# A change to a kernel

A Trainium2 kernel in raw Bass. Each change is traced through the code before it is run; then its result is given, and at the end why.

## The inputs

From the reference program:

~~~python
D_MODEL = 1024
BATCH = 1
SEQ = 512
DEPTH = 2
N_MIXERS = 2
SSM_GROUP = 16
SSM_GROUPS = D_MODEL // SSM_GROUP
SSM_STATE = 64
CONV_WIDTH = 3
FFN_HIDDEN = ((8 * D_MODEL + 3 * 256 - 1) // (3 * 256)) * 256
N_SSM_LAYERS = (DEPTH + 1) // 2
N_CONV_LAYERS = DEPTH // 2
RMS_EPS = 1e-6
DT_MIN = 1e-3
DT_MAX = 1e-1
N_ATTN_LAYERS = (DEPTH + 1) // 2
N_HGRN_LAYERS = DEPTH // 2
ATTN_HEAD_DIM = 64
ATTN_HEADS = D_MODEL // ATTN_HEAD_DIM
DILATED_PATTERNS = ((128, 1), (512, 4), (2048, 16))
N_GROUPS = len(DILATED_PATTERNS)
ROPE_THETA = 10000.0
HGRN_EXPAND = 128
HGRN_HEADS = D_MODEL // HGRN_EXPAND
HGRN_DK = HGRN_EXPAND
HGRN_DV = D_MODEL // HGRN_HEADS
HGRN_CHUNK = 64
D_FF = 4 * D_MODEL
LN_EPS = 1e-5
DEEPNORM_ALPHA = (2 * DEPTH) ** 0.25
DEEPNORM_BETA = (8 * DEPTH) ** -0.25
F32 = jnp.float32
_drawn_inputs = setup_inputs
def setup_inputs(seed=0):
    out = dict(first_inputs(seed))
    for name, value in second_inputs(seed + 1).items():
        if name != "x":
            out[name + "_2"] = value
    return out
def setup_inputs(seed=0):
    import zlib
    import numpy as np
    out = dict(_drawn_inputs(seed))
    spreads = {}
    factors = {'norm1_g': 4.498,
     'norm2_g': 6.319,
     'b_ada': 2.91,
     'ssm_a_re': 64.0,
     'ssm_a_im': 47.384,
     'ssm_log_step': 55.64,
     'ssm_b_re': 64.0,
     'ssm_b_im': 64.0,
     'ssm_c_re': 64.0,
     'ssm_c_im': 64.0,
     'final_g': 2.819,
     'hgrn_norm_g_2': 24.077,
     'lb_logits_2': 8.0}
    for name, (base, spread) in spreads.items():
        noise = np.random.default_rng([zlib.crc32(name.encode()), seed]).standard_normal(out[name].shape)
        drawn = base * np.exp(spread * noise) if base else spread * noise
        out[name] = __import__('jax').numpy.asarray(drawn.astype(out[name].dtype))
    for name, factor in factors.items():
        out[name] = (out[name] * factor).astype(out[name].dtype)
    return out
~~~

## The kernel

This version passes the check below. Parts that the changes do not touch are left out, as marked.

~~~python
# ... lines 1 to 3 stand in the diff
from concourse import mybir
from concourse.alu_op_type import AluOpType as ALU
F32 = mybir.dt.float32
F32R = mybir.dt.float32r
BF16 = mybir.dt.bfloat16
I32 = mybir.dt.int32
ACT = mybir.ActivationFunctionType
AX = mybir.AxisListType
P = 128
D = 1024
T = 512
KT = D // P
HALF = 4 * 512
# ... lines 17 to 19 left out
CL = 8
NC_S5 = T // CL
ALPHA = 4 ** 0.25
RMS_EPS, LN_EPS = 1e-6, 1e-5
# ... lines 24 to 29 stand in the diff
P_CONVO = P_CONV + 8
P_FFN_B = P_CONVO + 2
P_ATTN = P_FFN_B + 17
P_ATTNO = P_ATTN + 24
# ... lines 34 to 37 left out
N_PAIRS = P_FFN_D + 16
def half_width(p):
# ... lines 40 to 46 stand in the diff
        return (2048, 1024)
    return (2048, 2048)
def build(nc, xT, xU, cT, adaw, bada, norms, s5a, s5bc, s5d, wstream, convw, lnp, hgn, lbl,
          rot, masks, hmask, consts, jsel, gsel, out):
    with ExitStack() as ctx:
        masks = masks.bitcast(BF16)
        def sem(name):
            return ctx.enter_context(nc.semaphore(name))
        def sb(name, shape, dt=F32, c=ctx):
            return c.enter_context(nc.sbuf_tensor(name, shape, dt))
        X = sb("X", [P, KT, T])
        Gh = sb("Gh", [P, KT, T], F32R)
        Gl = sb("Gl", [P, KT, T], F32R)
# ... lines 60 to 73 stand in the diff
        Rn = sb("Rn", [P, T])
        PS = ctx.enter_context(nc.psum_tensor("PS", [P, 8, 512], F32))
# ... lines 76 to 81 left out
        GS = sb("GS", [P, 8, P], c=s5)
        JS = sb("JS", [1, 8, P], c=s5)
# ... lines 84 to 88 left out
        PW = sb("PW", [P, 2, 6, 32], c=s5)
# ... lines 90 to 109 left out
        yv = sb("yv", [P, T], c=s5)
        yg = sb("yg", [P, T], c=s5)
# ... lines 112 to 132 stand in the diff
        HM = sb("HM", [P, 4, P], c=hg)
        RST = sb("RST", [P, T], c=hg)
# ... lines 135 to 149 left out
        SS = sb("SS", [P, 7, P], c=hg)
        hg.close()
        cv = ExitStack()
# ... lines 153 to 158 stand in the diff
        xu_in = sem("xu_in")
        late_in = sem("late_in")
        raw_in = [sem("raw_in0"), sem("raw_in1")]
        ada_used = sem("ada_used")
        ada2_in = [sem("ada2_in0"), sem("ada2_in1")]
        ada2_used, c2_in, c2_act = sem("ada2_used"), sem("c2_in"), sem("c2_act")
        split_h = sem("split_h")
        split_l = sem("split_l")
        acc_ready = sem("acc_ready")
        free_act = sem("free_act")
        free_dve = sem("free_dve")
# ... lines 170 to 186 left out
            def step(self, ins):
                ins.then_inc(self.s, 1)
                self.n += 1
            def sync(self):
                self.eng.wait_ge(self.s, self.n)
            def link(self, ins):
                self.step(ins)
                self.sync()
# ... lines 195 to 197 left out
        lb_diff, lb_done = sem("lb_diff"), sem("lb_done")
        hid_t = sem("hid_t")
# ... lines 200 to 206 stand in the diff
            "k1",
            "ln",
# ... lines 209 to 235 left out
        def _(sp):
# ... lines 237 to 240 left out
            sp.dma_start(X[:, :, :], xT).then_inc(x_in, 16)
            for a in range(2):
                sp.dma_start(raw[:, a, :], adaw[a]).then_inc(raw_in[a], 16)
            sp.dma_start(XU[:, :, :], xU).then_inc(xu_in, 16)
# ... lines 245 to 251 stand in the diff
                    if isinstance(p, int) and p == 0:
                        sp.wait_ge(ada_used, N_ADA_S5 - 1 + h)
                    else:
                        sp.wait_ge(split_l, 2 * p - 1 + h)
                    sp.dma_start(raw[:, h, 0:widths[h]], wstream[p][:, h * HALF:h * HALF + widths[h]]).then_inc(raw_in[h], 16)
            def load_run(first, end):
                with sp.Fori(0, end - first) as i:
                    load(first + i, half_width(first))
# ... lines 260 to 267 left out
            load_run(P_CONVO, P_FFN_B)
            load_swiglu(P_FFN_B)
# ... lines 270 to 282 stand in the diff
            sp.wait_ge(nm_x, 8 * 6)
            for dst, src in ((HM[:, :, :], hmask[:, 0:4 * P].rearrange("p (r k) -> p r k", r=4)), (RST[:, :], hmask[:, 4 * P:4 * P + T])):
                sp.dma_start(dst, src).then_inc(late_in, 16)
# ... lines 286 to 293 left out
        def _(pe):
# ... lines 295 to 379 left out
            def wait_pair(p):
                pe.wait_ge(split_l, 2 * p + 2)
                if not isinstance(p, int) or p >= 2:
                    pe.wait_ge(free_act, p - 1)
                    pe.wait_ge(free_dve, p - 1)
            def product(p, s, kt, nt, xh, xl, by_k=False, ready=None, lead=4):
                wait_pair(p)
                w = nt * P
                def one(k, m):
                    if ready is not None and m == 0:
                        ready(k)
                    c0 = (k // 4) * HALF + (k % 4) * w + m * P
                    o = PS[:, 4 * s + m, :]
                    mm(o, Wh[:, s, c0:c0 + P], xl[:, k, :], start=k == 0, stop=False)
                    mm(o, Wl[:, s, c0:c0 + P], xh[:, k, :], start=False, stop=False)
                    last = mm(o, Wh[:, s, c0:c0 + P], xh[:, k, :], start=False, stop=k == kt - 1)
                    if k == kt - 1:
                        last.then_inc(acc_ready, 1 if m < nt - 1 else 5 - nt)
                if by_k:
                    for k in range(lead):
                        for m in range(nt):
                            one(k, m)
                    for m in range(nt):
                        for k in range(lead, kt):
                            one(k, m)
                else:
                    for m in range(nt):
                        for k in range(kt):
                            one(k, m)
            def after_norm(n):
                return lambda k: pe.wait_ge(nm_l, 8 * (n - 1) + k + 1)
# ... lines 411 to 444 left out
            for j in range(3):
                product(P_SSM + j, j % 2, KT, 4, Gh, Gl, by_k=j == 0,
                        ready=(lambda k: pe.wait_ge(s5_s["gl"], k + 1)) if j == 0 else None)
            last_product(P_SSM + 3, 1, KT)
            swiglu(P_FFN_A, 1, "A")
            for j in range(8):
                product(P_CONV + j, (P_CONV + j) % 2, KT, 3, Hh, Hl, by_k=j == 0, ready=after_norm(2) if j == 0 else None)
# ... lines 452 to 522 stand in the diff
                wait_pair(p + 1)
                for r in range(4):
                    for k in range(KT):
                        c0 = (k // 4) * HALF + (k % 4) * 256
                        o = PS[:, 4 + r, 0:256]
                        tk = slice(r * P, (r + 1) * P)
                        mm(o, Hl[:, k, tk], Wh[:, 1, c0:c0 + 256], start=k == 0, stop=False)
                        mm(o, Hh[:, k, tk], Wl[:, 1, c0:c0 + 256], start=False, stop=False)
                        last = mm(o, Hh[:, k, tk], Wh[:, 1, c0:c0 + 256], start=False, stop=k == KT - 1)
# ... lines 532 to 575 left out
        def _(act):
# ... lines 577 to 589 left out
            def rsqrt_estimate(n):
                act.wait_ge(nm_v, n + 1)
                o.link(A(nv[:, 1, :], nv[:, 2, :], ACT.Ln))
                A(Rn[:, :], nv[:, 1, :], ACT.Exp, scale=-0.5).then_inc(nm_r0, 1)
            def split(p, widths):
                s = p % 2
                for h in range(2):
# ... lines 597 to 603 stand in the diff
            def norm(n, shift=None):
# ... lines 605 to 647 left out
            split(0, half_width(0))
            for j in range(4):
# ... lines 650 to 656 stand in the diff
                for m in range(2):
                    if j:
                        act.wait_ge(hid_f, 2 * (j - 1) + m + 1)
                    act.wait_ge(acc_ready, 4 * p + 3 + m)
# ... lines 661 to 683 left out
            def down_pair(p):
                ahead(p)
                act.sem_inc(free_act, 1)
# ... lines 687 to 712 left out
            for j in range(2):
                down_pair(P_CONVO + j)
# ... lines 715 to 756 stand in the diff
                    for j in range(4):
# ... lines 758 to 821 left out
        def _(dve):
            o = Order(dve, v_ord)
            V_ = nc.vector
            TT, TS, STT = V_.tensor_tensor, V_.tensor_scalar, V_.scalar_tensor_tensor
            link, step, sync = o.link, o.step, o.sync
            def low(p, widths):
# ... lines 828 to 835 stand in the diff
            def newton(r, v, a, b):
# ... lines 837 to 841 left out
            def ada(a):
                dve.wait_ge(raw_in[a % 2], 16 * (a // 2 + 1))
                for m in range(2):
                    w = raw[:, a % 2, m * D:(m + 1) * D]
                    ins = STT(w, w, 1.0, c_act[:, :], ALU.mult, ALU.mult, accum_out=MODS[:, 2 * a + m:2 * a + m + 1])
# ... lines 847 to 1053 left out
            def add_square(n, k):
                if 1 <= k < KT - 1:
# ... lines 1056 to 1058 left out
                    TT(SQA, SQA, sq[:, k % 2, :], ALU.add).then_inc(nm_sa, 1)
            low(0, half_width(0))
            for j in range(4):
# ... lines 1062 to 1068 stand in the diff
                if j == 3:
                    dve.wait_ge(ada2_used, 8)
# ... lines 1071 to 1136 left out
            def up_swiglu(p, g0):
# ... lines 1138 to 1144 left out
                dve.sem_inc(free_dve, 1)
                for m in range(2):
# ... lines 1147 to 1154 stand in the diff
                            add_square(final, k)
                    dve.wait_ge(acc_ready, 4 * p + m + 1)
                    ins = add(m0 + m, PS[:, 4 * (p % 2) + m, :])
# ... lines 1158 to 1194 left out
            def deepnorm(first):
                if first:
                    return lambda k, ps: STT(X[:, k, :], X[:, k, :], ALPHA, ps, ALU.mult, ALU.add)
                return lambda k, ps: TT(X[:, k, :], X[:, k, :], ps, ALU.add)
# ... lines 1199 to 1214 left out
            LAST = {1: P_FFN_A - 1, 2: P_CONV - 1, 3: P_FFN_B - 1, 4: P_ATTN - 1, 5: P_FFN_C - 1, 6: P_HGRN - 1, 7: P_FFN_D - 1, 8: N_PAIRS - 1}
            norm(1, lambda k: AM[:, 1, k:k + 1], lambda k: MODS[:, 24 + k:25 + k], RMS_EPS)
            swiglu(P_FFN_A, 40, 2)
            dve.wait_ge(ada2_used, 2 * N_ADA - N_ADA_S5)
            link(TT(MODS[:, 48:96], MODS[:, 48:96], bada2[:, 24:72], ALU.add))
            for n, c0 in ((2, 56), (3, 80)):
# ... lines 1221 to 1227 stand in the diff
                p = P_CONV + j
# ... lines 1229 to 1244 left out
            for j in range(2):
                down(P_CONVO + j, 4 * j, lambda k, ps: STT(X[:, k, :], ps, MODS[:, 64 + k:65 + k], X[:, k, :], ALU.mult, ALU.add), 3)
# ... lines 1247 to 1298 stand in the diff
                ahead(p)
# ... lines 1300 to 1365 left out
        def _(pool):
            g_ = nc.gpsimd
            n = [0]
            def link(ins):
                ins.then_inc(pord, 1)
                n[0] += 1
                pool.wait_ge(pord, n[0])
            pord = sem("pool_ord")
            pool.wait_ge(s5_s["tab"], 1)
            for t in range(KT):
# ... lines 1376 to 1404 left out
                pool.sem_inc(s5_s["e"], 1)
            pool.wait_ge(s5_s["gl"], KT)
# ... lines 1407 to 1412 stand in the diff
                pool.dma_start(adab[:, a % 2, :], adaw[N_ADA_S5 + a]).then_inc(ada2_in[a % 2], 16)
def layout(x, c, norm1_g, norm2_g, w_ada, b_ada, ssm_a_re, ssm_a_im, ssm_log_step, ssm_b_re, ssm_b_im, ssm_c_re, ssm_c_im,
# ... lines 1415 to 1441 left out
    def add(w):
        k = w.shape[0] // P
        n = w.shape[1]
        w = w.reshape(k, P, n).transpose(1, 0, 2)
        blk = np.zeros((P, 2, HALF), f)
        blk[:, 0, :4 * n] = w[:, 0:4].reshape(P, -1)
        blk[:, 1, :(k - 4) * n] = w[:, 4:].reshape(P, -1)
        pairs.append(blk.reshape(P, 2 * HALF))
# ... lines 1450 to 1466 left out
        add(np.asarray(conv_w_out)[0][:, 512 * j:512 * j + 512])
# ... lines 1468 to 1475 stand in the diff
    def sq_relu(wu, wd):
# ... lines 1477 to 1483 left out
    for un in range(4):
# ... lines 1485 to 1497 left out
    ang = (np.arange(T, dtype=f)[:, None] * inv.astype(f)[None, :]).astype(f)
    cosr, sinr = np.cos(ang).astype(f).T, np.sin(ang).astype(f).T
# ... lines 1500 to 1514 stand in the diff
    h[:, 0:4 * P] = np.tile(hm, (1, 4))
    h[:, 4 * P:4 * P + T] = (np.arange(T) % 64 != 0).astype(f)[None]
# ... lines 1517 to 1529 left out
def kernel(**inputs):
# ... lines 1531 to 1535 left out
    for name in NAMES:
        arr = arrays[name]
        feed[name] = arr
        args.append(nc.dram_tensor(name, arr.shape, mybir.dt.from_np(arr.dtype), kind="ExternalInput").ap())
# ... lines 1540 to 1544 left out
~~~

## The check

Each version is built for the chip and then run in the instruction-level simulator with its race detector on. The run must end, and the outputs must be finite and agree with the reference within bounds. A version can fail by a data race, a semaphore race, a deadlock, NaN or inf, wrong values, a read of memory that it has not written, or a refusal by the build. The simulator fills memory that was never written with NaN and refuses most reads of bytes that still belong to an earlier tile.

## Change 1, to the kernel above

~~~diff
--- before.py
+++ after.py
@@ -1,3 +1,4 @@
+import itertools
 import math
 from contextlib import ExitStack
 import numpy as np
@@ -24,6 +25,7 @@
 N_ADA = 24
 N_ADA_S5 = 12
 NEG = -1.0e30
+KEY0 = (0, 0, 32, 64)
 P_SSM = 0
 P_FFN_A = P_SSM + 4
 P_CONV = P_FFN_A + 17
@@ -40,7 +42,7 @@
     if P_CONV <= p < P_CONVO:
         return (4 * 384, 4 * 384)
     if P_ATTN <= p < P_ATTNO:
-        return {0: (2048, 2048), 1: (1024, 1024), 2: (1536, 1536)}[(p - P_ATTN) % 3]
+        return (4 * 384, 4 * 384)
     if P_HGRN <= p < P_HGRNO:
         return {0: (2048, 2048), 1: (1024, 1024)}[(p - P_HGRN) % 2]
     if p in (P_FFN_A + 15, P_FFN_A + 16, P_FFN_B + 15, P_FFN_B + 16):
@@ -60,14 +62,12 @@
         raw = sb("raw", [P, 2, HALF])
         cst = sb("cst", [P, 3 * P + 4])
         ident, ones_d, ones_h = cst[:, 0:P], cst[:, P:2 * P], cst[:, 2 * P:3 * P]
-        identb = sb("identb", [P, P], BF16)
         MODS = sb("MODS", [P, 96])
         NRM = sb("NRM", [P, 5, KT])
         AM = sb("AM", [P, 4, KT])
         LNP = sb("LNP", [P, 8, KT])
         CW = sb("CW", [P, 3, KT])
         HG = sb("HG", [P, KT])
-        bada2 = sb("bada2", [P, 72])
         LB = sb("LB", [P, 4, KT])
         S5D = sb("S5D", [P, KT])
         sq = sb("sq", [P, 2, T])
@@ -112,21 +112,30 @@
         s5.close()
         Hh = sb("Hh", [P, KT, T], F32R)
         Hl = sb("Hl", [P, KT, T], F32R)
-        Wh = sb("Wh", [P, 2, 2 * HALF], F32R)
-        Wl = sb("Wl", [P, 2, 2 * HALF], F32R)
+        ws = ExitStack()
+        Wh = sb("Wh", [P, 2, 2 * HALF], F32R, c=ws)
+        Wl = sb("Wl", [P, 2, 2 * HALF], F32R, c=ws)
+        ws.close()
+        WhA, WlA, QKb = [], [], []
+        for w, name in ((WhA, "WhA"), (WlA, "WlA")):
+            for s in range(2):
+                w.append(sb(name + str(s), [P, 8 * 384], F32R))
+                QKb.append(sb(name + "_QK" + str(s), [P, 2, T]))
         tmp = sb("tmp", [P, 4, T])
         nv = sb("nv", [P, 3, T])
         mu = sb("mu", [P, T])
         SQA = nv[:, 1, :]
         at = ExitStack()
         ROT = tmp[:, 2:4, :]
-        MK0 = sb("MK0", [P, 4, 512], BF16, c=at)
-        MK1 = sb("MK1", [P, 256], BF16, c=at)
+        MK = sb("MK", [P, 4, 512], BF16, c=at)
         QK = sb("QK", [P, 6, T], c=at)
-        V = sb("V", [P, 4, 3 * P], c=at)
-        swp = mu
-        Pr = nv[:, :, :].rearrange("p a t -> p (a t)")[:, 0:768]
-        PT = nv[:, :, :].rearrange("p a t -> p (a t)")[:, 768:1536]
+        V0 = sb("V0", [P, 6, P], c=at)
+        V12 = sb("V12", [P, 4, 2 * P], c=at)
+        QKT = ([QKb[x // 2][:, x % 2, :] for x in range(6)], [QK[:, x, :] for x in range(6)])
+        swp = (mu, Rn)
+        Pr = (nv[:, 0, :], nv[:, 1, :])
+        PT = (nv[:, 2, :], sq[:, 0, :])
+        V0T = sq[:, 1, :]
         sm = sb("sm", [P, 2, 4], c=at)
         at.close()
         hg = ExitStack()
@@ -153,6 +162,7 @@
         CVb = sb("CVb", [P, 2 + T], c=cv)
         adab = sb("adab", [P, 2, HALF], c=cv)
         c_act2 = sb("c_act2", [P, D], c=cv)
+        bada2 = sb("bada2", [P, 72], c=cv)
         cv.close()
         consts_in = sem("consts_in")
         x_in = sem("x_in")
@@ -200,7 +210,37 @@
         hid_f = sem("hid_f")
         hid_h = sem("hid_h")
         hid_l = sem("hid_l")
-        at_s = {n: sem("at_" + n) for n in ("swap", "swf", "qk", "v", "s", "max", "p", "pn", "pt", "ptc", "o", "otl")}
+        at_s = {n: sem("at_" + n) for n in (
+            "swap",
+            "qf",
+            "swf",
+            "qk",
+            "v0t",
+            "v0x",
+            "v0",
+            "v",
+            "s",
+            "max",
+            "p",
+            "pn",
+            "pt",
+            "ptc",
+            "o",
+            "otl")}
+        def by_block(a, f):
+            return a[:, 256 * f:256 * f + 256].rearrange("p (b r n) -> p r b n", b=4, r=2)
+        def by_class2(a, f):
+            return a[:, 256 * f:256 * f + 256].rearrange("p (r b n) -> p r b n", r=2, b=4)
+        def w_part(w, wa, p, h, n):
+            if P_ATTN <= p < P_ATTNO:
+                return wa[p % 2][:, h * n:(h + 1) * n]
+            return w[:, p % 2, h * HALF:h * HALF + n]
+        def w_high(p, h, n):
+            return w_part(Wh, WhA, p, h, n)
+        def w_low(p, h, n):
+            return w_part(Wl, WlA, p, h, n)
+        def attn_bank(un, i):
+            return (11 * un + i) % 4
         hg_s = {n: sem("hg_" + n) for n in (
             "sf",
             "f",
@@ -245,7 +285,7 @@
             for a in range(2, N_ADA_S5):
                 sp.wait_ge(ada_used, a - 1)
                 sp.dma_start(raw[:, a % 2, :], adaw[a]).then_inc(raw_in[a % 2], 16)
-            for dst, src in ((LNP[:, :, :], lnp), (CW[:, :, :], convw), (HG[:, :], hgn), (LB[:, 0:2, :], lbl), (bada2[:, :], bada[:, 24:96])):
+            for dst, src in ((LNP[:, :, :], lnp), (CW[:, :, :], convw), (HG[:, :], hgn), (LB[:, 0:2, :], lbl)):
                 sp.dma_start(dst, src).then_inc(late_in, 16)
             def load(p, widths):
                 for h in range(2):
@@ -270,13 +310,9 @@
             load(P_ATTN, half_width(P_ATTN))
             load(P_ATTN + 1, half_width(P_ATTN + 1))
             sp.wait_ge(nm_x, 8 * 4)
-            for dst, src in ((ROT[:, :, :], rot[:, :, :]), (MK0[:, :, :], masks[:, 0:4 * 512].rearrange("p (r k) -> p r k", r=4)),
-                             (MK1[:, :], masks[:, 4 * 512:4 * 512 + 256]), (identb[:, :], masks[:, 4 * 512 + 256:4 * 512 + 384])):
+            for dst, src in ((ROT[:, :, :], rot[:, :, :]), (MK[:, :, :], masks[:, :, :])):
                 sp.dma_start(dst, src).then_inc(late_in, 16)
-            load(P_ATTN + 2, half_width(P_ATTN + 2))
-            with sp.Fori(0, 7) as i:
-                for q in range(3):
-                    load(P_ATTN + 3 + 3 * i + q, half_width(P_ATTN + q))
+            load_run(P_ATTN + 2, P_ATTNO)
             load_run(P_ATTNO, P_HGRN)
             load(P_HGRN, half_width(P_HGRN))
             load(P_HGRN + 1, half_width(P_HGRN + 1))
@@ -452,71 +488,160 @@
             product(P_CONVO, P_CONVO % 2, KT, 4, Gh, Gl, by_k=True, ready=after_hidden(HID["CV"]))
             last_product(P_CONVO + 1, 3, KT)
             swiglu(P_FFN_B, 3, "B")
-            pe.wait_ge(late_in, 16 * 9)
+            def attn_free(un, i):
+                i -= 4
+                if i < 0:
+                    un, i = un - 1, i + 11
+                if un < 0:
+                    return
+                if i < 6:
+                    pe.wait_ge(at_s["qf"], 6 * un + i + 1)
+                elif i == 6:
+                    pe.wait_ge(at_s["v0t"], 2 * un + 2)
+                elif i < 9:
+                    pe.wait_ge(at_s["v"], 2 * un + i - 6)
+                else:
+                    pe.wait_ge(at_s["v0"], 2 * un + i - 8)
+            def attn_k(p, m, bank, k):
+                c0 = k * 384 + m * P
+                o = PS[:, bank, :]
+                mm(o, WhA[p % 2][:, c0:c0 + P], Hl[:, k, :], start=k == 0, stop=False)
+                mm(o, WlA[p % 2][:, c0:c0 + P], Hh[:, k, :], start=False, stop=False)
+                return mm(o, WhA[p % 2][:, c0:c0 + P], Hh[:, k, :], start=False, stop=k == KT - 1)
+            def attn_tile(un, i):
+                p, m = P_ATTN + 3 * un + i // 3, i % 3
+                if m == 0:
+                    pe.wait_ge(split_l, 2 * p + 2)
+                attn_free(un, i)
+                for k in range(KT):
+                    last = attn_k(p, m, attn_bank(un, i), k)
+                last.then_inc(acc_ready, 2 if m == 2 and i < 6 else 1)
+            def attn_values(un, i):
+                p = P_ATTN + 3 * un + 2
+                attn_free(un, i)
+                for r in (2 * i - 14, 2 * i - 13):
+                    tk = slice(r * P, (r + 1) * P)
+                    o = PS[:, attn_bank(un, i), 256 * (r % 2):256 * (r % 2) + 256]
+                    for k in range(KT):
+                        c0 = k * 384 + P
+                        mm(o, Hl[:, k, tk], WhA[p % 2][:, c0:c0 + 256], start=k == 0, stop=False)
+                        mm(o, Hh[:, k, tk], WlA[p % 2][:, c0:c0 + 256], start=False, stop=False)
+                        last = mm(o, Hh[:, k, tk], WhA[p % 2][:, c0:c0 + 256], start=False, stop=k == KT - 1)
+                last.then_inc(acc_ready, 2 if i == 7 else 1)
+            def attn_dense(un, i):
+                if i < 7:
+                    attn_tile(un, i)
+                else:
+                    attn_values(un, i)
+            def attn_value_blocks(un):
+                pe.wait_ge(at_s["v0t"], 2 * un + 2)
+                for i, firsts in ((9, (0, 64)), (10, (32,))):
+                    attn_free(un, i)
+                    for w, n0 in enumerate(firsts):
+                        for hf in range(2):
+                            j = 2 * w + hf
+                            c0 = 256 * hf + 2 * n0
+                            last = nc.tensor.transpose(PS[:, attn_bank(un, i), j * P:(j + 1) * P], V0T[:, c0:c0 + P], ident)
+                    last.then_inc(at_s["v0x"], 1)
+            def scores(un, r):
+                if r == 0:
+                    pe.wait_ge(at_s["qk"], 6 * (un + 1))
+                    if un == 0:
+                        pe.wait_ge(late_in, 16 * 6)
+                        pe.wait_ge(free_act, P_ATTN)
+                        pe.wait_ge(free_dve, P_ATTN)
+                if un or r:
+                    pe.wait_ge(at_s["ptc"], 8 * un + 2 * r)
+                t = QKT[un % 2]
+                rows = (slice(0, 64), slice(64, 128))
+                for a in range(4):
+                    for h in range(2):
+                        k0 = t[1][rows[h]].rearrange("p (f c) -> p f c", f=2)[:, :, 2 * KEY0[a]:2 * KEY0[a] + P]
+                        mm(PS[32 * a:32 * a + 32, 4 + h, 0:256], t[0][rows[h], r * P + 32 * a:r * P + 32 * a + 32], k0, start=True, stop=True)
+                for x in (1, 2):
+                    for h in range(2):
+                        last = mm(PS[:, 4 + h, P + x * P:2 * P + x * P], t[2 * x][rows[h], r * P:(r + 1) * P], t[2 * x + 1][rows[h], r * P:(r + 1) * P],
+                                  start=True, stop=True)
+                last.then_inc(at_s["s"], 1)
+            def transposes(un, r):
+                for h in range(2):
+                    pe.wait_ge(at_s["pn"], 8 * un + 2 * r + h + 1)
+                    for j in range(4):
+                        last = nc.tensor.transpose(PS[:, 4 + h, j * P:(j + 1) * P], Pr[h][:, j * P:(j + 1) * P], ident)
+                    last.then_inc(at_s["pt"], 1)
+            def outputs(un, r):
+                if r == 0:
+                    pe.wait_ge(at_s["v"], 2 * un + 2)
+                    pe.wait_ge(at_s["v0"], 2 * un + 2)
+                    if un:
+                        pe.wait_ge(at_s["otl"], un)
+                pe.wait_ge(at_s["ptc"], 8 * un + 2 * r + 2)
+                def one(h, v, j, lo, hi, start=False, stop=False):
+                    return mm(PS[64 * h:64 * h + 64, 6, r * P + lo:r * P + hi], v[:, 64 * h:64 * h + 64], PT[h][:, j * P + lo:j * P + hi],
+                              start=start, stop=stop, skip_group_check=True)
+                for x in range(2):
+                    for h in range(2):
+                        one(h, V12[:, r, x * P:(x + 1) * P], 2 + x, 0, P, start=x == 0)
+                for w, (lo, hi) in ((0, (0, 64)), (2, (64, 96)), (1, (96, P))):
+                    for hf in range(2):
+                        for h in range(2):
+                            last = one(h, V0[:, 2 * w + hf, :], hf, lo, hi, stop=hf == 1)
+                last.then_inc(at_s["o"], 1)
             for un in range(8):
-                p = P_ATTN + 3 * un
-                product(p, p % 2, KT, 4, Hh, Hl, by_k=un == 0, ready=after_norm(4) if un == 0 else None)
-                if un:
-                    pe.wait_ge(at_s["otl"], 2 * un)
-                product(p + 1, (p + 1) % 2, KT, 2, Hh, Hl)
-                p2 = p + 2
-                s = p2 % 2
-                wait_pair(p2)
-                for r in range(4):
-                    tk = slice(r * P, (r + 1) * P)
-                    o = PS[:, 4 * s + r, 0:3 * P]
-                    for k in range(KT):
-                        c0 = (k // 4) * HALF + (k % 4) * 384
-                        mm(o, Hl[:, k, tk], Wh[:, s, c0:c0 + 384], start=k == 0, stop=False)
-                        mm(o, Hh[:, k, tk], Wl[:, s, c0:c0 + 384], start=False, stop=False)
-                        last = mm(o, Hh[:, k, tk], Wh[:, s, c0:c0 + 384], start=False, stop=k == KT - 1)
-                    last.then_inc(acc_ready, 1)
-                sb0, tb0 = 4 * (1 - s), 4 * s
-                pe.wait_ge(free_act, p2)
-                pe.wait_ge(free_dve, p2)
-                pe.wait_ge(at_s["qk"], 6 * (un + 1))
-                def scores(g):
-                    h, r = g // 4, g % 4
-                    b = sb0 + 2 * (g % 2)
-                    rows = slice(64 * h, 64 * h + 64)
-                    q = [QK[rows, 2 * x, r * P:(r + 1) * P] for x in range(3)]
-                    k = [QK[rows, 2 * x + 1, r * P:(r + 1) * P] for x in range(3)]
-                    tot = 8 * un + g
-                    if g >= 2:
-                        pe.wait_ge(at_s["p"], tot - 1)
-                    mm(PS[:, b, :], identb[:, :], MK0[:, r, :], start=True, stop=False)
-                    mm(PS[:, b, :], q[0], QK[rows, 1, :], start=False, stop=True)
-                    mm(PS[:, b + 1, 0:256], identb[:, :], MK1[:, :], start=True, stop=False, skip_group_check=True)
-                    mm(PS[:, b + 1, 0:P], q[1], k[1], start=False, stop=False, skip_group_check=True)
-                    mm(PS[:, b + 1, P:2 * P], q[2], k[2], start=False, stop=True, skip_group_check=True).then_inc(at_s["s"], 1)
-                scores(0)
-                def outputs(g):
-                    tot = 8 * un + g
-                    h, r = g // 4, g % 4
-                    pe.wait_ge(at_s["ptc"], tot + 1)
-                    for j in range(6):
-                        v = V[:, j, 64 * h:64 * h + 64] if j < 4 else V[:, r, (j - 3) * P + 64 * h:(j - 3) * P + 64 * h + 64]
-                        last = mm(PS[64 * h:64 * h + 64, tb0 + 2 + h, r * P:(r + 1) * P], v, PT[:, j * P:(j + 1) * P], start=j == 0, stop=j == 5)
-                    last.then_inc(at_s["o"], 1)
-                for g in range(8):
-                    if g < 7:
-                        scores(g + 1)
-                    if g:
-                        outputs(g - 1)
-                    tot = 8 * un + g
-                    pe.wait_ge(at_s["pn"], tot + 1)
-                    if g == 0:
-                        pe.wait_ge(at_s["v"], un + 1)
-                    if g == 0 and un:
-                        pe.wait_ge(at_s["ptc"], tot)
-                    for j in range(6):
-                        last = nc.tensor.transpose(PS[:, tb0 + j // 4, (j % 4) * P:(j % 4) * P + P], Pr[:, j * P:(j + 1) * P], ident)
-                    last.then_inc(at_s["pt"], 1)
-                outputs(7)
-            product(P_ATTNO, P_ATTNO % 2, KT, 4, Gh, Gl, by_k=True, ready=lambda k: pe.wait_ge(at_s["otl"], 2 * (k + 1)))
+                if un == 0:
+                    wait_pair(P_ATTN)
+                    ready = after_norm(4)
+                    for k in range(4):
+                        ready(k)
+                        for m in range(3):
+                            attn_k(P_ATTN, m, m, k)
+                    for m in range(3):
+                        for k in range(4, KT):
+                            if m == 0:
+                                ready(k)
+                            last = attn_k(P_ATTN, m, m, k)
+                        last.then_inc(acc_ready, 2 if m == 2 else 1)
+                    for i in range(3, 9):
+                        attn_dense(0, i)
+                else:
+                    scores(un - 1, 0)
+                    attn_dense(un, 0)
+                    for r in range(4):
+                        transposes(un - 1, r)
+                        attn_dense(un, 2 * r + 1)
+                        outputs(un - 1, r)
+                        if r < 3:
+                            scores(un - 1, r + 1)
+                        attn_dense(un, 2 * r + 2)
+                attn_value_blocks(un)
+            p = P_ATTNO
+            filler = iter([(m, k) for m in range(4) for k in range(KT - 1)])
+            def out_part(m, k):
+                c0 = (k // 4) * HALF + (k % 4) * 512 + m * P
+                o = PS[:, m, :]
+                mm(o, Wh[:, 0, c0:c0 + P], Gl[:, k, :], start=k == 0, stop=False)
+                mm(o, Wl[:, 0, c0:c0 + P], Gh[:, k, :], start=False, stop=False)
+                return mm(o, Wh[:, 0, c0:c0 + P], Gh[:, k, :], start=False, stop=k == KT - 1)
+            def fill(n):
+                for m, k in itertools.islice(filler, n):
+                    if m == 0:
+                        pe.wait_ge(at_s["otl"], k + 1)
+                    out_part(m, k)
+            scores(7, 0)
+            wait_pair(p)
+            for r in range(4):
+                fill(4)
+                transposes(7, r)
+                fill(3)
+                outputs(7, r)
+                if r < 3:
+                    scores(7, r + 1)
+            pe.wait_ge(at_s["otl"], 8)
+            for m in range(4):
+                out_part(m, KT - 1).then_inc(acc_ready, 1)
             last_product(P_ATTNO + 1, 5, KT, 0)
             sq_relu(P_FFN_C, 5, "C", 1)
-            pe.wait_ge(late_in, 16 * 11)
+            pe.wait_ge(late_in, 16 * 8)
             for un in range(4):
                 p = P_HGRN + 2 * un
                 product(p, 0, KT, 4, Hh, Hl, by_k=un == 0, ready=after_norm(6) if un == 0 else None, lead=6)
@@ -597,7 +722,7 @@
                     act.wait_ge(raw_in[h], 16 * (N_ADA_S5 // 2 + p + 1))
                     if h == 0 and p >= 2:
                         act.wait_ge(acc_ready, 4 * (p - 1))
-                    nc.scalar.copy(Wh[:, s, h * HALF:h * HALF + widths[h]], raw[:, h, 0:widths[h]]).then_inc(split_h, 1)
+                    nc.scalar.copy(w_high(p, h, widths[h]), raw[:, h, 0:widths[h]]).then_inc(split_h, 1)
             def ahead(p):
                 if p + 1 < N_PAIRS:
                     split(p + 1, half_width(p + 1))
@@ -650,7 +775,7 @@
                 p = P_SSM + j
                 ahead(p)
                 if j == 0:
-                    act.wait_ge(c2_in, 16)
+                    act.wait_ge(c2_in, 32)
                     A(c_act2[:, :], c_act2[:, :], ACT.Silu).then_inc(c2_act, 1)
                 if j:
                     squares(1, range(2 * j - 2, 2 * j))
@@ -715,42 +840,82 @@
             norm(3, lambda k: MODS[:, 72 + k:73 + k])
             swiglu(P_FFN_B)
             norm(4)
-            nsw = 0
+            def attn_swap(un, i):
+                n = 6 * un + i
+                act.wait_ge(acc_ready, 4 * (P_ATTN + 3 * un + i // 3) + i % 3 + 1)
+                if n >= 2:
+                    act.wait_ge(at_s["swf"], n - 1)
+                for a in range(4):
+                    ins = nc.scalar.copy(swp[i % 2][32 * a:32 * a + 32, :], PS[32 * (a ^ 1):32 * (a ^ 1) + 32, attn_bank(un, i), :])
+                ins.then_inc(at_s["swap"], 1)
+            def attn_exp(un, r):
+                for h in range(2):
+                    act.wait_ge(at_s["max"], 8 * un + 2 * r + h + 1)
+                    j = 2 * (r % 2) + h
+                    A(Pr[h][:, :], Pr[h][:, :], ACT.Exp, bias=sm[:, 0, j:j + 1], scale=-1.0, accum_out=sm[:, 1, j:j + 1]).then_inc(at_s["p"], 1)
+            def attn_pt(un, r):
+                for h in range(2):
+                    act.wait_ge(at_s["pt"], 8 * un + 2 * r + h + 1)
+                    if un or r:
+                        act.wait_ge(at_s["o"], 4 * un + r)
+                    nc.scalar.copy(PT[h][:, :], PS[:, 4 + h, :]).then_inc(at_s["ptc"], 1)
+            def attn_v0t(un):
+                act.wait_ge(acc_ready, 4 * (P_ATTN + 3 * un + 2) + 1)
+                if un:
+                    act.wait_ge(at_s["v0x"], 2 * un)
+                for f in range(2):
+                    nc.scalar.copy(by_block(V0T, f), by_class2(PS[:, attn_bank(un, 6), :], f)).then_inc(at_s["v0t"], 1)
+            def attn_v12(un, i):
+                act.wait_ge(acc_ready, 4 * (P_ATTN + 3 * un + 2) + i - 4)
+                if un:
+                    act.wait_ge(at_s["o"], 4 * un)
+                nc.scalar.copy(V12[:, 2 * i - 14:2 * i - 12, :].rearrange("p r e -> p (r e)"), PS[:, attn_bank(un, i), :]).then_inc(at_s["v"], 1)
+            def attn_v0(un):
+                for i, lo, hi in ((9, 0, 4), (10, 4, 6)):
+                    act.wait_ge(at_s["v0x"], 2 * un + i - 8)
+                    nc.scalar.copy(V0[:, lo:hi, :].rearrange("p j e -> p (j e)"), PS[:, attn_bank(un, i), 0:(hi - lo) * P]).then_inc(at_s["v0"], 1)
+            def split_half(p, h):
+                act.wait_ge(raw_in[h], 16 * (N_ADA_S5 // 2 + p + 1))
+                if h == 0:
+                    act.wait_ge(acc_ready, 4 * (p - 1))
+                if p == P_ATTNO:
+                    act.wait_ge(at_s["s"], 28)
+                w = half_width(p)[h]
+                nc.scalar.copy(w_high(p, h, w), raw[:, h, 0:w]).then_inc(split_h, 1)
             for un in range(8):
                 p = P_ATTN + 3 * un
-                for q in range(3):
-                    ahead(p + q)
-                    s = (p + q) % 2
-                    if q == 2:
-                        act.wait_ge(acc_ready, 4 * (p + 3))
-                        nc.scalar.copy(V[:, :, :], PS[:, 4 * s:4 * s + 4, 0:3 * P]).then_inc(at_s["v"], 1)
-                        act.wait_ge(at_s["v"], un + 1)
-                        act.sem_inc(free_act, 1)
-                        continue
-                    for m in range((4, 2)[q]):
-                        act.wait_ge(acc_ready, 4 * (p + q) + m + 1)
-                        if nsw:
-                            act.wait_ge(at_s["swf"], nsw)
-                        nsw += 1
-                        for a in range(4):
-                            ins = nc.scalar.copy(swp[32 * a:32 * a + 32, :], PS[32 * (a ^ 1):32 * (a ^ 1) + 32, 4 * s + m, :])
-                        ins.then_inc(at_s["swap"], 1)
-                    act.wait_ge(at_s["swap"], nsw)
-                    act.sem_inc(free_act, 1)
-                for g in range(8):
-                    tot = 8 * un + g
-                    act.wait_ge(at_s["max"], tot + 1)
-                    if tot:
-                        act.wait_ge(at_s["pt"], tot)
-                    b = 4 * (1 - (p + 2) % 2) + 2 * (g % 2)
-                    A(Pr[:, :], PS[:, b:b + 2, :].rearrange("p b n -> p (b n)")[:, 0:768], ACT.Exp, bias=sm[:, 0, g % 4:g % 4 + 1],
-                      scale=0.125, accum_out=sm[:, 1, g % 4:g % 4 + 1]).then_inc(at_s["p"], 1)
-                    act.wait_ge(at_s["pt"], tot + 1)
-                    if tot:
-                        act.wait_ge(at_s["o"], tot)
-                    nc.scalar.copy(PT[:, :], PS[:, 4 * ((p + 2) % 2):4 * ((p + 2) % 2) + 2, :].rearrange("p b n -> p (b n)")[:, 0:768]).then_inc(at_s["ptc"], 1)
-            for j in range(2):
-                down_pair(P_ATTNO + j)
+                for i in range(9):
+                    if i == 0:
+                        if un:
+                            attn_v12(un - 1, 8)
+                            attn_v0(un - 1)
+                            act.sem_inc(free_act, 3)
+                    elif i < 7:
+                        attn_swap(un, i - 1)
+                    elif i == 7:
+                        attn_v0t(un)
+                    else:
+                        attn_v12(un, 7)
+                    if un and i % 2 == 0 and i < 8:
+                        attn_exp(un - 1, i // 2)
+                    if un and i % 2 == 1:
+                        attn_pt(un - 1, i // 2)
+                    if i % 3 < 2:
+                        split_half(p + i // 3 + 1, i % 3)
+            attn_v12(7, 8)
+            attn_v0(7)
+            act.wait_ge(at_s["v0"], 16)
+            act.sem_inc(free_act, 2)
+            attn_exp(7, 0)
+            attn_pt(7, 0)
+            ahead(P_ATTNO)
+            for r in range(1, 4):
+                attn_exp(7, r)
+                attn_pt(7, r)
+            act.wait_ge(at_s["ptc"], 64)
+            act.sem_inc(free_act, 1)
+            act.sem_inc(free_act, 1)
+            down_pair(P_ATTNO + 1)
             norm(5, lambda k: LNP[:, 1, k:k + 1])
             def sq_relu(p0):
                 for ci in range(4):
@@ -828,8 +993,8 @@
                 s = p % 2
                 for h in range(2):
                     dve.wait_ge(split_h, 2 * p + h + 1)
-                    w = slice(h * HALF, h * HALF + widths[h])
-                    TT(Wl[:, s, w], raw[:, h, 0:widths[h]], Wh[:, s, w].bitcast(F32), ALU.subtract).then_inc(split_l, 1)
+                    w = w_high(p, h, widths[h]).bitcast(F32)
+                    TT(w_low(p, h, widths[h]), raw[:, h, 0:widths[h]], w, ALU.subtract).then_inc(split_l, 1)
             def ahead(p):
                 if p + 1 < N_PAIRS:
                     low(p + 1, half_width(p + 1))
@@ -1062,7 +1227,7 @@
                 p = P_SSM + j
                 ahead(p)
                 if j == 0:
-                    dve.wait_ge(late_in, 16 * 5)
+                    dve.wait_ge(late_in, 16 * 4)
                     dve.wait_ge(c2_act, 1)
                 ada2(2 * j)
                 ada2(2 * j + 1)
@@ -1147,8 +1312,9 @@
                     hidden_out(hc[1] + m, g0 + m)
                 hc[0] += 2
                 hc[1] += 2
-            def down(p, m0, add, final=None, ln=False):
-                ahead(p)
+            def down(p, m0, add, final=None, ln=False, fetch=True):
+                if fetch:
+                    ahead(p)
                 for m in range(4):
                     if final is not None and m0 == 4:
                         for k in range(1, 4) if m == 0 else (3 + m,):
@@ -1221,7 +1387,7 @@
                 link(STT(AM[:, n, :], MODS[:, c0:c0 + 8], 1.0, NRM[:, n, :], ALU.add, ALU.mult))
             dve.sem_inc(s5_s["mods"], 1)
             norm(2, lambda k: AM[:, 2, k:k + 1], lambda k: MODS[:, 48 + k:49 + k], RMS_EPS)
-            dve.wait_ge(late_in, 16 * 5)
+            dve.wait_ge(late_in, 16 * 4)
             TT(LB[:, 2, :], LB[:, 1, :], LB[:, 0, :], ALU.subtract).then_inc(lb_diff, 1)
             link(V_.memset(CVb[:, 0:2], 0.0))
             for j in range(8):
@@ -1247,52 +1413,75 @@
             norm(3, lambda k: AM[:, 3, k:k + 1], lambda k: MODS[:, 72 + k:73 + k], RMS_EPS)
             swiglu(P_FFN_B, 88, 4)
             norm(4, lambda k: NRM[:, 4, k:k + 1], None, RMS_EPS)
-            nsw = 0
-            dve.wait_ge(late_in, 16 * 9)
+            dve.wait_ge(late_in, 16 * 6)
+            def attn_rot(un, i):
+                n = 6 * un + i + 1
+                dve.wait_ge(at_s["swap"], n)
+                if i == 0 and un >= 2:
+                    dve.wait_ge(at_s["s"], 4 * (un - 1))
+                TT(tmp[:, 0, :], PS[:, attn_bank(un, i), :], ROT[:, 0, :], ALU.mult).then_inc(at_s["qf"], 1)
+                TT(tmp[:, 1, :], swp[i % 2][:, :], ROT[:, 1, :], ALU.mult).then_inc(at_s["swf"], 1)
+                dve.wait_ge(at_s["qf"], n)
+                dve.wait_ge(at_s["swf"], n)
+                if i == 1:
+                    for f in range(2):
+                        ins = TT(by_block(QKT[un % 2][1], f), by_class2(tmp[:, 0, :], f), by_class2(tmp[:, 1, :], f), ALU.add)
+                        if f == 0:
+                            step(ins)
+                    ins.then_inc(at_s["qk"], 1)
+                    sync()
+                else:
+                    TT(QKT[un % 2][i], tmp[:, 0, :], tmp[:, 1, :], ALU.add).then_inc(at_s["qk"], 1)
+                dve.wait_ge(at_s["qk"], n)
+            def attn_max(un, r):
+                dve.wait_ge(at_s["s"], 4 * un + r + 1)
+                for h in range(2):
+                    j = 2 * (r % 2) + h
+                    V_.tensor_tensor_reduce(Pr[h][:, :], PS[:, 4 + h, :], MK[:, r, :], -0.125, 3.0e38, ALU.add, ALU.min, sm[:, 0, j:j + 1]).then_inc(at_s["max"], 1)
+            def attn_weights(un, r):
+                for h in range(2):
+                    j = 2 * (r % 2) + h
+                    dve.wait_ge(at_s["p"], 8 * un + 2 * r + h + 1)
+                    link(V_.reciprocal(sm[:, 1, j:j + 1], sm[:, 1, j:j + 1]))
+                    TS(Pr[h][:, :], Pr[h][:, :], sm[:, 1, j:j + 1], None, ALU.mult).then_inc(at_s["pn"], 1)
+            def attn_out(un):
+                dve.wait_ge(at_s["o"], 4 * un + 4)
+                src = PS[:, 6, :].rearrange("p (r n) -> p r n", r=4)
+                hi = Gh[:, un, :].rearrange("p (n r) -> p r n", r=4)
+                link(V_.tensor_copy(hi, src))
+                TT(Gl[:, un, :].rearrange("p (n r) -> p r n", r=4), src, hi.bitcast(F32), ALU.subtract).then_inc(at_s["otl"], 1)
+            def low_half(p, h):
+                dve.wait_ge(split_h, 2 * p + h + 1)
+                w = half_width(p)[h]
+                TT(w_low(p, h, w), raw[:, h, 0:w], w_high(p, h, w).bitcast(F32), ALU.subtract).then_inc(split_l, 1)
             for un in range(8):
                 p = P_ATTN + 3 * un
-                for q in range(3):
-                    ahead(p + q)
-                    s = (p + q) % 2
-                    if q == 2:
-                        dve.sem_inc(free_dve, 1)
-                        continue
-                    for m in range((4, 2)[q]):
-                        nsw += 1
-                        dve.wait_ge(at_s["swap"], nsw)
-                        step(TT(tmp[:, 0, :], PS[:, 4 * s + m, :], ROT[:, 0, :], ALU.mult))
-                        TT(tmp[:, 1, :], swp[:, :], ROT[:, 1, :], ALU.mult).then_inc(at_s["swf"], 1)
-                        dve.wait_ge(at_s["swf"], nsw)
-                        sync()
-                        TT(QK[:, 4 * q + m, :], tmp[:, 0, :], tmp[:, 1, :], ALU.add).then_inc(at_s["qk"], 1)
-                        dve.wait_ge(at_s["qk"], nsw)
-                    dve.sem_inc(free_dve, 1)
-                def head_out(h):
-                    dve.wait_ge(at_s["o"], 8 * un + 4 * h + 4)
-                    rows = slice(64 * h, 64 * h + 64)
-                    src = PS[rows, 4 * ((p + 2) % 2) + 2 + h, :].rearrange("p (r n) -> p r n", r=4)
-                    hi = Gh[rows, un, :].rearrange("p (n r) -> p r n", r=4)
-                    link(V_.tensor_copy(hi, src))
-                    TT(Gl[rows, un, :].rearrange("p (n r) -> p r n", r=4), src, hi.bitcast(F32), ALU.subtract).then_inc(at_s["otl"], 1)
-                for g in range(8):
-                    tot = 8 * un + g
-                    sl = slice(g % 4, g % 4 + 1)
-                    dve.wait_ge(at_s["s"], tot + 1)
-                    b = 4 * (1 - (p + 2) % 2) + 2 * (g % 2)
-                    link(V_.reduce_max(sm[:, 0, sl], PS[:, b:b + 2, :].rearrange("p b n -> p (b n)")[:, 0:768], AX.X))
-                    TS(sm[:, 0, sl], sm[:, 0, sl], -0.125, None, ALU.mult).then_inc(at_s["max"], 1)
-                    if g == 5:
-                        head_out(0)
-                    dve.wait_ge(at_s["p"], tot + 1)
-                    link(V_.reciprocal(sm[:, 1, sl], sm[:, 1, sl]))
-                    TS(Pr[:, :], Pr[:, :], sm[:, 1, sl], None, ALU.mult).then_inc(at_s["pn"], 1)
-                head_out(1)
-            for j in range(2):
-                down(P_ATTNO + j, 4 * j, deepnorm(True), 5, True)
+                for i in range(9):
+                    if un and i % 2 == 0 and i < 8:
+                        attn_max(un - 1, i // 2)
+                    if 1 <= i < 7:
+                        attn_rot(un, i - 1)
+                    if un and i % 2 == 0 and i < 8:
+                        attn_weights(un - 1, i // 2)
+                    if un and i == 8:
+                        attn_out(un - 1)
+                    if i % 3 < 2:
+                        low_half(p + i // 3 + 1, i % 3)
+                dve.sem_inc(free_dve, 3 if un < 7 else 2)
+            for r in range(4):
+                attn_max(7, r)
+                attn_weights(7, r)
+                if r == 0:
+                    ahead(P_ATTNO)
+            attn_out(7)
+            dve.wait_ge(at_s["otl"], 8)
+            dve.sem_inc(free_dve, 1)
+            down(P_ATTNO, 0, deepnorm(True), 5, True, False)
+            down(P_ATTNO + 1, 4, deepnorm(True), 5, True)
             norm(5, lambda k: LNP[:, 0, k:k + 1], lambda k: LNP[:, 1, k:k + 1], LN_EPS, ln=0)
             sq_relu(P_FFN_C, 6)
             norm(6, lambda k: LNP[:, 2, k:k + 1], lambda k: LNP[:, 3, k:k + 1], LN_EPS, ln=1)
-            dve.wait_ge(late_in, 16 * 11)
+            dve.wait_ge(late_in, 16 * 8)
             dve.wait_ge(lb_done, 1)
             for un in range(4):
                 p = P_HGRN + 2 * un
@@ -1407,6 +1596,7 @@
             pool.wait_ge(s5_s["y"], KT)
             pool.wait_ge(s5_s["mods"], 1)
             pool.dma_start(c_act2[:, :], cT).then_inc(c2_in, 16)
+            pool.dma_start(bada2[:, :], bada[:, 24:96]).then_inc(c2_in, 16)
             for a in range(2 * N_ADA - N_ADA_S5):
                 if a >= 2:
                     pool.wait_ge(ada2_used, a - 1)
@@ -1468,8 +1658,8 @@
     swiglu(np.asarray(w_ffn_in)[1], np.asarray(w_ffn_out)[1])
     wa = np.asarray(attn_w_in_2)[0].reshape(D, 3, 3, 8, P)
     for un in range(8):
-        add(np.concatenate([wa[:, 0, 0, un], wa[:, 0, 1, un], wa[:, 1, 0, un], wa[:, 1, 1, un]], 1))
-        add(np.concatenate([wa[:, 2, 0, un], wa[:, 2, 1, un]], 1))
+        add(np.concatenate([wa[:, 0, 0, un], wa[:, 0, 1, un], wa[:, 1, 0, un]], 1))
+        add(np.concatenate([wa[:, 1, 1, un], wa[:, 2, 0, un], wa[:, 2, 1, un]], 1))
         add(np.concatenate([wa[:, 0, 2, un], wa[:, 1, 2, un], wa[:, 2, 2, un]], 1))
     for j in range(2):
         add(np.asarray(attn_w_out_2)[0][:, 512 * j:512 * j + 512])
@@ -1500,15 +1690,16 @@
     cm = np.arange(T).reshape(P, 4).T.reshape(T)
     cosr, sinr = cosr[:, cm], sinr[:, cm]
     a["rot"] = np.ascontiguousarray(np.stack([np.tile(cosr, (4, 1)), np.concatenate([-sinr, sinr, -sinr, sinr])], 1))
-    m = np.zeros((P, 4 * 512 + 256 + P), f)
+    m = np.zeros((P, 4, 512), f)
+    n0 = np.array(KEY0)[i // 32]
+    c = np.arange(256)
+    key = 4 * (n0[:, None] + (c // 64 % 2 * 32 + c % 32)[None, :]) + (c // P * 2 + c // 32 % 2)[None, :]
+    d1 = i[:, None] - i[None, :]
     for r in range(4):
-        dist = (4 * i + r)[:, None] - cm[None, :]
-        ok = (dist >= 0) & (dist <= P)
-        m[:, 512 * r:512 * r + 512] = np.where(ok, 0.0, NEG)
-    d1 = i[:, None] - i[None, :]
-    m[:, 2048:2048 + P] = np.where(d1 >= 0, 0.0, NEG)
-    m[:, 2048 + P:2048 + 2 * P] = np.where((d1 >= 0) & (d1 % 4 == 0), 0.0, NEG)
-    m[:, 2304:] = np.eye(P)
+        dist = (4 * i + r)[:, None] - key
+        m[:, r, 0:256] = np.where((dist >= 0) & (dist <= P), 0.0, NEG)
+        m[:, r, 256:384] = np.where(d1 >= 0, 0.0, NEG)
+        m[:, r, 384:512] = np.where((d1 >= 0) & (d1 % 4 == 0), 0.0, NEG)
     a["masks"] = (m.view(np.uint32) >> 16).astype(np.uint16)
     h = np.zeros((P, 4 * P + T + 64), f)
     hm = ((i[:, None] <= i[None, :]) & (i[:, None] // 64 == i[None, :] // 64)).astype(f)
~~~

### Trace

1. The diff in order.
 - itertools and KEY0 are added, and all attention pairs get widths 1536/1536.
 - identb goes; bada2 moves into the cv overlay and loads on c2_in.
 - WhA/WlA/QKb overlay Wh/Wl. MK, V0 and V12 replace MK0/MK1 and V. swp, Pr, PT and V0T alias mu, Rn, nv and sq.
 - The at_s semaphores grow. late_in counts become 4, 6 and 8.
 - PE, ACT and DVE attention become a pipeline: dense tiles in banks 0-3, scores in 4-5, outputs in 6.
 - The P_ATTNO product becomes a filler.
 - The host changes weight packing and masks.

2. Overlay. A Wh slot is 4096*4 = 16384 bytes. WhA0 is 12288 and its QKb 4096, so WhA0, QKb[0], WhA1, QKb[1] tile Wh exactly, and QKb[2], QKb[3] are the tails of the Wl slots. P_ATTN = 48, P_ATTNO = 72. Is pair 48 split over live weights? `act.wait_ge(acc_ready, 4 * (p - 1))` gives 188, which is pair 46 in the same slot. Unit 0's first QKT[0] write follows swap, which follows acc_ready 193, behind every earlier read of the tails.

3. Does pair 72, full width, overwrite QKb[0] while read? `act.wait_ge(at_s["s"], 28)`: units 0..6 give 4 each = 28, so scores(6,3) is done and unit 7 uses QK. The DVE low part waits for split_h of the same pair. Pair 73 comes later on ACT, covers QKb[1], also last read at 28, and waits acc_ready 288, the end of pair 71.

4. Loads. late_in is 4 DMAs, then ROT and MK = 6, then HM and RST = 8; every wait matches. bada2: `wait_ge(c2_in, 32)` needs both DMAs, then c2_act orders DVE. It is 288 bytes while identb and bada2 leave 544 in the base; at grows by about 512 bytes net. The s5 declarations are left out, but the new DMA sits behind the same pool waits as c_act2.

5. acc_ready. Tiles 0,1,2 add 1,1,2; tiles 3-5 likewise; i=6 adds 1, i=7 adds 2, i=8 adds 1: four per pair. `attn_v12` waits +3 for i=7 and +4 for i=8. Unit 7 ends at 288.

6. Dense banks, (11un+i)%4. Each tile waits for index minus 4. Unit 1, i=0 is bank 3, last used by unit 0 i=7: v >= 1. i=1: i=8, v >= 2. i=2: i=9, v0 >= 1. i=4: qf >= 7, incremented by the DVE read that itself waited for swap, so ACT's read is done too. i=10 waits i=6: v0t >= 2un+2. Unit 0 i=0..3 use banks 0-3 after wait_pair(48). Every reuse is covered.

7. Swap and rotation. swp[i%2] is rewritten after swf >= n-1, the read of n-2. Is Rn still needed by norm 4? ACT writes it after tile 1, whose matmuls need all of Hl. QKT reuse at unit 2 waits s >= 4, unit 0's four scores. tmp is reused after the qk wait; for i=1 the first half is counted by step and sync.

8. Scores. Banks 4 and 5 are freed of pair 47 by free_act and free_dve >= 48. Two row tiles of 64 rows could meet in one bank; h picks bank 4+h, so they never share one here; the Trainium skill's PSUM page says that different row tiles are not able to access the same PSUM bank at the same time. Later scores wait ptc >= 8un+2r.

9. Softmax. Pr = -0.125*(s+mask), its min is -max/8, and exp(-Pr+min) is the wanted value; masked entries give exp(-1.25e29) = 0. DVE has one PSUM input. Pr[h] is rewritten after s of the next r, behind the transposes that read it. PT waits o >= 4un+r. nv and sq were last used by norm 4, which precedes these writes through acc_ready.

10. Key order. by_block stores (b, r, n) per half; k0 takes 128 columns at 2*n0 in each half. The mask key is 4*(n0+32*(c//64%2)+c%32)+2*(c//128)+c//32%2: the same order. For a=3 the window needs n from 64; KEY0[3] = 64. For a=1, 0. V0: firsts (0,64) fill j 0..3, (32,) fills 4..5; outputs use w=0 for columns 0-64, w=2 for 64-96, w=1 for 96-128, starts 0, 32, 64. Correct.

11. Output accumulation in bank 6. The x=0 matmul starts with all 128 columns of the head's two quadrants; V0 parts add on set bits. The next r's start clears bits, not data. Unit un waits otl >= un before overwriting bank 6. V12 is rewritten after o >= 4un; V0 after v0x, which follows outputs in PE order.

12. Is there a cycle? Middle unit: PE runs scores 0, tile 0, transposes 0, tile 1, outputs 0, scores 1, tile 2, transposes 1. ACT: exp 0, swap 0, pt 0, swap 1, exp 1, swap 2, pt 1. DVE: max 0, weights 0, rot 0, max 1, rot 1, weights 1. Transposes 1 needs tile 1 only; pt 1 needs tile 2, issued before. Near the end, pt 3 waits behind v0t, which needs tile 6, issued before transposes 3. Splits of p+1, p+2, p+3 at i=0/1, 3/4, 6/7 need completed pairs and their own loads, and pair 72's also `at_s["s"]` at 28. No cycle.

13. Tail. free_act: 48+21 = 69, +2 = 71, +1, +1 = 73, down_pair 74. free_dve: 69, 71, 72, 73, 74. wait_pair(72) wants 71 and split_l 146, both reachable. The filler holds 4*7 = 28 parts, consumed 4*(4+3) = 28; k=6 needs otl 7, from attn_out(6) at unit 7 i=8. The last parts wait otl 8 and raise acc_ready to 292. Banks 4-7 for pair 73 wait free_dve 72, after otl 8, and free_act 72, after ptc 64.

14. Host packing is q0,k0,q1 | k1,q2,k2 | v0,v1,v2, matching QKT indices and `c0 = k * 384 + P`. The loader's run from P_ATTN+2 has constant widths. New APs have at most three free dimensions; partitions start at multiples of 32.

15. Nothing found fails. The riskiest new access is pair 72's split over the QKb tails, closed by `act.wait_ge(at_s["s"], 28)`. Residual risk lies in unprinted last_product, norm code and the semantics of tensor_tensor_reduce. The forecast is a pass.

Verdict before the run: it passes the check (chance of passing: 83 in 100).

### Result

The version passed the check. It also gave the right result on a Trainium2 chip.

## Why change 1 passed

A near version was refused by the build:

~~~text
AssertionError: matmul: the stationary operand (lhsT) lowers to [[1024, 128], [128, 2], [1, 64]], which must be a [K, M] pattern with exactly one free dimension (got 3 dims including the partition dim); slice or rearrange lhsT so its free dims merge (the compiler back end: "RHS AP can only have one free dimension")
  line 1705, in kernel: build(nc, *args, o)
  line 311, in build: @block.tensor
  line 598, in _: attn_value_blocks(un)
  line 526, in attn_value_blocks: last = nc.tensor.transpose(PS[:, attn_bank(un, i), j * P:(j + 1) * P], vt[:, 2 * hf:2 * hf + 2, n0:n0 + 64], ident)
~~~

From that version to this one (the hunks that bear on the fault; 8 others are left out):

~~~diff
--- before.py
+++ after.py
@@ -222,4 +228,16 @@
             "o",
             "otl")}
+        def by_block(a, f):
+            return a[:, 256 * f:256 * f + 256].rearrange("p (b r n) -> p r b n", b=4, r=2)
+        def by_class2(a, f):
+            return a[:, 256 * f:256 * f + 256].rearrange("p (r b n) -> p r b n", r=2, b=4)
+        def w_part(w, wa, p, h, n):
+            if P_ATTN <= p < P_ATTNO:
+                return wa[p % 2][:, h * n:(h + 1) * n]
+            return w[:, p % 2, h * HALF:h * HALF + n]
+        def w_high(p, h, n):
+            return w_part(Wh, WhA, p, h, n)
+        def w_low(p, h, n):
+            return w_part(Wl, WlA, p, h, n)
         def attn_bank(un, i):
             return (11 * un + i) % 4
@@ -480,5 +498,5 @@
                     pe.wait_ge(at_s["qf"], 6 * un + i + 1)
                 elif i == 6:
-                    pe.wait_ge(at_s["v0t"], un + 1)
+                    pe.wait_ge(at_s["v0t"], 2 * un + 2)
                 elif i < 9:
                     pe.wait_ge(at_s["v"], 2 * un + i - 6)
@@ -517,6 +535,5 @@
                     attn_values(un, i)
             def attn_value_blocks(un):
-                pe.wait_ge(at_s["v0t"], un + 1)
-                vt = V0T.rearrange("p (r n) -> p r n", r=4)
+                pe.wait_ge(at_s["v0t"], 2 * un + 2)
                 for i, firsts in ((9, (0, 64)), (10, (32,))):
                     attn_free(un, i)
@@ -524,5 +541,6 @@
                         for hf in range(2):
                             j = 2 * w + hf
-                            last = nc.tensor.transpose(PS[:, attn_bank(un, i), j * P:(j + 1) * P], vt[:, 2 * hf:2 * hf + 2, n0:n0 + 64], ident)
+                            c0 = 256 * hf + 2 * n0
+                            last = nc.tensor.transpose(PS[:, attn_bank(un, i), j * P:(j + 1) * P], V0T[:, c0:c0 + P], ident)
                     last.then_inc(at_s["v0x"], 1)
             def scores(un, r):
@@ -539,5 +557,5 @@
                 for a in range(4):
                     for h in range(2):
-                        k0 = t[1][rows[h]].rearrange("p (r n) -> p r n", r=4)[:, :, KEY0[a]:KEY0[a] + 64]
+                        k0 = t[1][rows[h]].rearrange("p (f c) -> p f c", f=2)[:, :, 2 * KEY0[a]:2 * KEY0[a] + P]
                         mm(PS[32 * a:32 * a + 32, 4 + h, 0:256], t[0][rows[h], r * P + 32 * a:r * P + 32 * a + 32], k0, start=True, stop=True)
                 for x in (1, 2):
@@ -846,5 +864,6 @@
                 if un:
                     act.wait_ge(at_s["v0x"], 2 * un)
-                nc.scalar.copy(V0T[:, :], PS[:, attn_bank(un, 6), :]).then_inc(at_s["v0t"], 1)
+                for f in range(2):
+                    nc.scalar.copy(by_block(V0T, f), by_class2(PS[:, attn_bank(un, 6), :], f)).then_inc(at_s["v0t"], 1)
             def attn_v12(un, i):
                 act.wait_ge(acc_ready, 4 * (P_ATTN + 3 * un + 2) + i - 4)
@@ -1405,5 +1424,13 @@
                 dve.wait_ge(at_s["qf"], n)
                 dve.wait_ge(at_s["swf"], n)
-                TT(QKT[un % 2][i], tmp[:, 0, :], tmp[:, 1, :], ALU.add).then_inc(at_s["qk"], 1)
+                if i == 1:
+                    for f in range(2):
+                        ins = TT(by_block(QKT[un % 2][1], f), by_class2(tmp[:, 0, :], f), by_class2(tmp[:, 1, :], f), ALU.add)
+                        if f == 0:
+                            step(ins)
+                    ins.then_inc(at_s["qk"], 1)
+                    sync()
+                else:
+                    TT(QKT[un % 2][i], tmp[:, 0, :], tmp[:, 1, :], ALU.add).then_inc(at_s["qk"], 1)
                 dve.wait_ge(at_s["qk"], n)
             def attn_max(un, r):
@@ -1667,8 +1693,9 @@
     m = np.zeros((P, 4, 512), f)
     n0 = np.array(KEY0)[i // 32]
-    key = 4 * (n0[:, None, None] + np.arange(64)[None, None, :]) + np.arange(4)[None, :, None]
+    c = np.arange(256)
+    key = 4 * (n0[:, None] + (c // 64 % 2 * 32 + c % 32)[None, :]) + (c // P * 2 + c // 32 % 2)[None, :]
     d1 = i[:, None] - i[None, :]
     for r in range(4):
-        dist = (4 * i + r)[:, None] - key.reshape(P, 256)
+        dist = (4 * i + r)[:, None] - key
         m[:, r, 0:256] = np.where((dist >= 0) & (dist <= P), 0.0, NEG)
         m[:, r, 256:384] = np.where(d1 >= 0, 0.0, NEG)
~~~

The tightest place is the block transpose of the values. `attn_value_blocks` needs two classes and 64 consecutive n from `V0T` in one instruction. The near version sliced `vt[:, 2 * hf:2 * hf + 2, n0:n0 + 64]`; the build printed it as `[[1024, 128], [128, 2], [1, 64]]`. The message gives the rule: the stationary operand must have exactly one free dimension, and steps 128 and 1 with 64 elements do not merge.

This version stores the data so that the wanted columns are contiguous. ACT writes each half through `by_block`, in order block, class, n, and the transpose reads `V0T[:, c0:c0 + P]` with `c0 = 256 * hf + 2 * n0`: one run of 128 columns.

The new order must be the same for keys, mask and values. `by_block(QKT[un % 2][1], f)` reorders k0, the scores slice `2 * KEY0[a]:2 * KEY0[a] + P` in each half, and the host's `c // 64 % 2 * 32 + c % 32` with `c // P * 2 + c // 32 % 2` numbers the same columns. The score slice still has two free dimensions, but it is the moving operand, which this build accepts. The copy is now two increments per unit, and both PE waits ask for `2 * un + 2`.

The trace in hindsight. Steps 10 and 14 come nearest to the deciding point. Step 10 recounts correctly: blocks of 32 n and two classes make 64 columns, so `n0` maps to `2 * n0`, and keys, mask and values agree. Step 14 counts free dimensions, "at most three", but never asks what the stationary operand of `nc.tensor.transpose` may have, so the rule the near version broke is not closed. Step 4 leans on the left-out s5 declarations, and step 15 names `last_product`, the norm code and `tensor_tensor_reduce` as doubts. The pass and the correct chip result show these worked in this kernel; they do not prove every timing on the chip free of races.

To carry over. When a change slices a matrix operand across classes or blocks, check that the stationary side, a transpose's input included, merges to one free dimension. If the storage order changes to get that, recompute the column order for keys, mask and values together.
